# A change to a kernel

A Trainium2 kernel in raw Bass. Each change is traced through the code before it is run; then its result is given, and at the end why.

## The inputs

From the reference program:

~~~python
D_MODEL = 1024
BATCH = 1
SEQ = 1024
DEPTH = 1
CHUNK = 64
Q_BLOCK = 2 * CHUNK
D_MIX = D_MODEL
ATTN_HEADS = 8
HEAD_DIM = 64
D_ATTN = ATTN_HEADS * HEAD_DIM
D_CONV = D_MIX - D_ATTN
CONV_WIDTH = 3
N_EXPERTS = 32
TOP_K = 4
D_EXPERT = D_MODEL
SWIGLU_LIMIT = 7.0
SWIGLU_ALPHA = 1.702
MOE_BLOCK = 128
N_MOD = 6
EPS = 1e-6
SPLITS = (D_ATTN, 2 * D_ATTN, 3 * D_ATTN, 3 * D_ATTN + ATTN_HEADS,
          3 * D_ATTN + ATTN_HEADS + D_CONV, 3 * D_ATTN + ATTN_HEADS + 2 * D_CONV)
D_IN_PROJ = 3 * D_ATTN + ATTN_HEADS + 3 * D_CONV
kernel_name = "hybrid_fox_shortconv_moe_adaln"
_drawn_inputs = setup_inputs
def setup_inputs(seed: int = 0) -> dict:
    key = jax.random.key(seed)
    ks = jax.random.split(key, 20)
    L, D = DEPTH, D_MODEL
    nrm = jax.random.normal
    return {
        "x": nrm(ks[0], (BATCH, SEQ, D), jnp.float32),
        "c": nrm(ks[1], (BATCH, D), jnp.float32),
        "w_ada": nrm(ks[2], (L, D, N_MOD * D), jnp.float32) * (0.5 * D ** -0.5),
        "b_ada": nrm(ks[3], (L, N_MOD * D), jnp.float32) * 0.01,
        "norm1_w": 1.0 + 0.1 * nrm(ks[4], (L, D), jnp.float32),
        "w_in": nrm(ks[5], (L, D, D_IN_PROJ), jnp.float32) * D ** -0.5,
        "b_forget": 3.0 + 0.5 * nrm(ks[6], (L, ATTN_HEADS), jnp.float32),
        "q_norm_w": 1.0 + 0.1 * nrm(ks[7], (L, HEAD_DIM), jnp.float32),
        "k_norm_w": 1.0 + 0.1 * nrm(ks[8], (L, HEAD_DIM), jnp.float32),
        "conv_w": nrm(ks[9], (L, CONV_WIDTH, D_CONV), jnp.float32) * CONV_WIDTH ** -0.5,
        "attn_out_norm_w": 1.0 + 0.1 * nrm(ks[10], (L, D_ATTN), jnp.float32),
        "conv_out_norm_w": 1.0 + 0.1 * nrm(ks[11], (L, D_CONV), jnp.float32),
        "w_out": nrm(ks[12], (L, D_MIX, D), jnp.float32) * D_MIX ** -0.5,
        "norm2_w": 1.0 + 0.1 * nrm(ks[13], (L, D), jnp.float32),
        "w_router": nrm(ks[14], (L, D, N_EXPERTS), jnp.float32) * D ** -0.5,
        "b_router": nrm(ks[15], (L, N_EXPERTS), jnp.float32) * 0.01,
        "w_gate_up": nrm(ks[16], (L, N_EXPERTS, D, 2 * D_EXPERT), jnp.float32) * D ** -0.5,
        "b_gate_up": nrm(ks[17], (L, N_EXPERTS, 2 * D_EXPERT), jnp.float32) * 0.01,
        "w_down": nrm(ks[18], (L, N_EXPERTS, D_EXPERT, D), jnp.float32) * D_EXPERT ** -0.5,
        "b_down": nrm(ks[19], (L, N_EXPERTS, D), jnp.float32) * 0.01,
    }
def setup_inputs(seed=0):
    import zlib
    import numpy as np
    out = dict(_drawn_inputs(seed))
    spreads = {}
    factors = {'b_ada': 3.027,
     'q_norm_w': 3.563,
     'k_norm_w': 3.945,
     'b_router': 6.101,
     'b_gate_up': 29.273,
     'b_down': 35.677}
    for name, (base, spread) in spreads.items():
        noise = np.random.default_rng([zlib.crc32(name.encode()), seed]).standard_normal(out[name].shape)
        drawn = base * np.exp(spread * noise) if base else spread * noise
        out[name] = __import__('jax').numpy.asarray(drawn.astype(out[name].dtype))
    for name, factor in factors.items():
        out[name] = (out[name] * factor).astype(out[name].dtype)
    return out
~~~

## The kernel

This version passes the check below. Parts that the changes do not touch are left out, as marked.

~~~python
import math
from contextlib import ExitStack
import concourse.bass as bass
from concourse import mybir
ALU = mybir.AluOpType
ACT = mybir.ActivationFunctionType
AX_X = mybir.AxisListType.X
F32 = mybir.dt.float32
F32R = mybir.dt.float32r
BF16 = mybir.dt.bfloat16
I32 = mybir.dt.int32
U32 = mybir.dt.uint32
P = 128
EPS = 1e-6
NEG = -(2.0 ** 100)
class Chain:
    def __init__(self, eng, sem, start=0):
        self.eng, self.sem, self.start, self.n = eng, sem, start, 0
    def link(self, ins):
        ins.then_inc(self.sem, 1)
        self.n += 1
        self.eng.wait_ge(self.sem, self.start + self.n)
class Shared:
    def semaphores(self, nc):
        self.held = []
        def sem(name):
            self.held.append(nc.alloc_semaphore(name=name))
            return self.held[-1]
        self.idle = sem(f"idle{nc.next_id()}")
        return sem
    def settle(self, eng):
        eng.sem_inc(self.idle, 1)
# ... lines 33 to 35 left out
def shared(nc, ctx, a, out):
    s = Shared()
    s.T, s.D = a["x"].shape[1], a["x"].shape[2]
    s.NT, s.KT = s.T // P, s.D // P
# ... lines 40 to 42 left out
    s.E, s.TOPK = a["w_gate_up"].shape[1], 4
    s.HALF = 512
    assert s.T == s.D == 1024 and s.DA == s.DC == 512 and s.HD == 64 and s.E == 32
    def sb(name, shape, dt, stack=ctx):
        return stack.enter_context(nc.sbuf_tensor(name, shape, dt))
    s.sb = sb
# ... lines 49 to 56 left out
    s.xn_d = dram("xn_d", [s.T, s.D], F32)
    s.list_d = dram("list_d", [s.E * s.T, 3], I32)
# ... lines 59 to 62 left out
    s.csilu = sb("csilu", [P, s.KT], F32)
    s.topw_all = sb("topw_all", [P, s.NT, s.TOPK], F32)
    s.table = sb("table", [1, 2, s.E + 1], I32)
# ... lines 66 to 71 stand in the diff
    T, D, NT, KT, CT, H, HD, HALF = s.T, s.D, s.NT, s.KT, s.CT, s.H, s.HD, s.HALF
    SW = 256
    PIECE = 2
    NP = KT // PIECE
    psum = s.psum
    DA, DC = s.DA, s.DC
    NADA = 2 * D // SW
# ... lines 79 to 102 left out
    with ExitStack() as ctx:
        def sb(name, shape, dt, stack=ctx):
            return stack.enter_context(nc.sbuf_tensor(name, shape, dt))
        sem = s.semaphores(nc)
# ... lines 107 to 139 left out
        c_in, x_in, small_in = sem("a_c_in"), [sem(f"a_x_in{i}") for i in range(2)], sem("a_small_in")
# ... lines 141 to 156 left out
        xrs_ok = sem("a_xrs_ok")
# ... lines 158 to 186 left out
        with nc.Block() as block:
# ... lines 188 to 297 left out
            def _(act):
# ... lines 299 to 305 left out
                for i in range(NT):
# ... lines 307 to 309 left out
                    nc.scalar.activation(s.convn[:, 0, :], xin[:, i, :], ACT.Square,
                                         accum_out=ss[:, i:i + 1]).then_inc(squares, 1)
                    if i % 4 == 3:
                        act.wait_ge(squares, i + 1)
                        act.wait_ge(consts, 1)
                        nc.scalar.activation(rs[:, i - 3:i + 1], ss[:, i - 3:i + 1], ACT.Sqrt, bias=s.eps[:, :],
                                             scale=1.0 / D).then_inc(xrs_ok, 1)
# ... lines 317 to 332 left out
                def root(k, bank):
                    if k >= 2:
                        act.wait_ge(qn_ok, k - 1)
                    nc.scalar.activation(rstd[k % 2][:, :], psum[:, bank + k % 2, :], ACT.Sqrt,
                                         bias=s.eps[:, :]).then_inc(rstd_ok, 1)
# ... lines 338 to 495 left out
            def _(pe):
# ... lines 497 to 523 left out
                for n, (j, kind, ct, h, tile) in enumerate(units):
# ... lines 525 to 534 left out
                    for q, (hx, wx, kt) in enumerate(steps):
                        st, sp_ = q == 0, q == len(steps) - 1
# ... lines 537 to 555 left out
def attention_block(nc, s, a):
    T, D, NT, KT, H, HD = s.T, s.D, s.NT, s.KT, s.H, s.HD
    psum = s.psum
    QB = 4
# ... lines 560 to 564 left out
    PW = 2048
# ... lines 566 to 596 left out
    with ExitStack() as ctx:
        def sb(name, shape, dt):
            return ctx.enter_context(nc.sbuf_tensor(name, shape, dt))
        sem = s.semaphores(nc)
# ... lines 601 to 623 left out
        with nc.Block() as block:
            @block.sync
            def _(sp):
# ... lines 627 to 630 left out
                for h in range(1, H):
                    i, rows = h % 2, slice(h * HD, (h + 1) * HD)
# ... lines 633 to 652 left out
            def _(pool):
# ... lines 654 to 665 left out
                for r in range(NPIECE):
                    cols = slice(r // KT * PW, (r // KT + 1) * PW)
# ... lines 668 to 678 left out
            def _(act):
                def exp(n):
# ... lines 681 to 686 left out
                    nc.scalar.activation(probs(n)[:, 0:(i + 1) * P], scores_bank(n), ACT.Exp, bias=mn[:, n:n + 1],
                                         scale=-1.0, accum_out=rsum[:, n:n + 1]).then_inc(exp_ok, 1)
# ... lines 689 to 695 left out
                for c in range(NCH):
# ... lines 697 to 706 left out
                    for r, at in scaled_at.items():
                        if c in (at, at + 1):
                            half = slice((c - at) * (PW // 2), (c - at + 1) * (PW // 2))
                            act.wait_ge(wp_in[r % 2], 16 * (r // 2 + 1))
                            nc.scalar.activation(wp[r % 2][:, half], wp[r % 2][:, half], ACT.Copy,
                                                 scale=s.csilu[:, r % KT:r % KT + 1]).then_inc(scaled_ok, 1)
# ... lines 713 to 753 left out
            def _(pe):
# ... lines 755 to 759 left out
                def scores(n):
# ... lines 761 to 770 left out
                    for c0 in range(0, L, 512):
# ... lines 772 to 774 left out
                        rows = slice(i * P, (i + 1) * P)
# ... lines 776 to 791 left out
                def values(c):
# ... lines 793 to 800 left out
                    last = kt == QB * (u % 2 + 1) - 1
# ... lines 802 to 828 left out
def mixer_block(nc, s, a):
    T, D, NT, KT, CT, E, K4 = s.T, s.D, s.NT, s.KT, s.CT, s.E, s.TOPK
    psum = s.psum
    SL = 512
# ... lines 833 to 835 left out
    with ExitStack() as ctx:
        def sb(name, shape, dt):
            return ctx.enter_context(nc.sbuf_tensor(name, shape, dt))
        sem = s.semaphores(nc)
# ... lines 840 to 843 left out
        gate1 = sb("c_gate1", [P, D], F32)
        awbc = sb("c_awbc", [P, s.DA], F32)
        n2bc = sb("c_n2bc", [P, D], F32)
        gain2, shift2 = sb("c_gain2", [P, D], F32), sb("c_shift2", [P, D], F32)
        wr = sb("c_wr", [P, KT, E], F32)
        brbc = sb("c_brbc", [P, E], F32)
        xt = [sb(f"c_xt{i}", [P, D], F32) for i in range(2)]
# ... lines 851 to 854 left out
        xn2 = [s.modacc[:, i * D:(i + 1) * D] for i in range(2)]
        h2T = [sb(f"c_h2T{i}", [P, KT, P], F32) for i in range(2)]
        dump, adump = sb("c_dump", [P, D], F32), sb("c_adump", [P, s.DA], F32)
        st = [sb(f"c_st{i}", [P, 8], F32) for i in range(2)]
        lg = sb("c_lg", [P, E], F32)
# ... lines 860 to 864 left out
        sel_before = sb("c_sel_before", [P, E], BF16)
        tri, ones_bf = sb("c_tri", [P, P], BF16), sb("c_ones_bf", [P, P], BF16)
# ... lines 867 to 873 stand in the diff
        crs = s.crs[:, :, :].rearrange("p a n -> p (a n)")
        cn_ok = sem("c_cn_ok")
        w_in = [sem(f"c_w_in{q}") for q in range(NP)]
        small_in, slab_in = sem("c_small_in"), sem("c_slab_in")
        x_in = [sem(f"c_x_in{i}") for i in range(2)]
        whi_ok, wlo_ok = sem("c_whi_ok"), sem("c_wlo_ok")
        consts, pool_own = sem("c_consts"), sem("c_pool_own")
        bc_mm, bc_ok, gain_ok = sem("c_bc_mm"), sem("c_bc_ok"), sem("c_gain_ok")
        assq, an_ok, at_mm, athi_ok, at_ok = sem("c_assq"), sem("c_an_ok"), sem("c_at_mm"), sem("c_athi_ok"), sem("c_at_ok")
        y_mm, x1_ok, ssq2, xn2_ok = sem("c_y_mm"), sem("c_x1_ok"), sem("c_ssq2"), sem("c_xn2_ok")
        x1_st, xn_st = [sem(f"c_x1_st{i}") for i in range(2)], [sem(f"c_xn_st{i}") for i in range(2)]
        h2_mm, h2_ok, lg_mm, sel_ok, pos_mm, slot_ok = (sem("c_" + n) for n in (
# ... lines 886 to 894 stand in the diff
                step(t, t % 2)
            with eng.Fori(0, (NT - 4) // 2) as q:
                step(2 * q + 3, 1)
                step(2 * q + 4, 0)
            for t in range(NT - 1, NT + 2):
# ... lines 900 to 905 stand in the diff
            @block.sync
            def _(sp):
                for dst, src in ((awbc[:, :], a["attn_out_norm_w"].broadcast_to([P, s.DA])),
                                 (n2bc[:, :], a["norm2_w"].broadcast_to([P, D])),
                                 (brbc[:, :], a["b_router"].broadcast_to([P, E])),
                                 (wr[:, :, :], a["w_router"][0].rearrange("(k p) e -> p k e", p=P))):
                    sp.dma_start(dst, src).then_inc(small_in, 16)
                for n, q in enumerate(PARTS):
                    part = slice(PIECE * q, PIECE * (q + 1))
                    sp.wait_ge(wlo_ok, n + 1)
                    sp.dma_start(s.slab[:, part, :], a["w_out"][0].rearrange("(k p) n -> p k n", p=P)
                                 [:, part, SL:2 * SL]).then_inc(w_in[q], 16)
                def step(t, b):
# ... lines 919 to 921 left out
                    if past(i, 2):
                        sp.wait_ge(xn2_ok, i - 1)
                        s.settle(sp)
                        sp.wait_ge(x1_st[b], 8 * (i - b))
                    sp.dma_start(xt[b][:, :], a["x"][0, bass.ds(i * P, P), :]).then_inc(x_in[b], 16)
                steps(sp, step, -1)
                sp.wait_ge(wlo_ok, NP * NS)
                for h in range(2):
                    sp.dma_start(s.slab[:, h * KT // 2:(h + 1) * KT // 2, :],
                                 a["w_gate_up"][0, 0].rearrange("(k p) n -> p k n", p=P)
                                 [:, h * KT // 2:(h + 1) * KT // 2, 0:SL]).then_inc(slab_in, 16)
                sp.wait_ge(topw_ok, 1)
                sp.dma_start(s.topw_d[0:T * K4, :].rearrange("(t p r) a -> p t (r a)", p=P, r=K4),
                             s.topw_all[:, :, :]).then_inc(topw_st, 16)
                sp.wait_ge(topw_st, 16)
                sp.wait_ge(slab_in, 32)
            @block.gpsimd
            def _(pool):
# ... lines 940 to 947 left out
                own.link(nc.gpsimd.iota(hotpos[:, 0, :].bitcast(I32), pattern=[[1, E]], base=0, channel_multiplier=0))
                own.link(nc.gpsimd.tensor_copy(iota_e[:, :], hotpos[:, 0, :].bitcast(I32)))
                for col in range(2):
                    own.link(nc.gpsimd.iota(entry[:, :, :, col], pattern=[[P, NT], [0, K4]], base=0,
                                            channel_multiplier=1))
                own.link(nc.gpsimd.iota(entry[:, :, :, 2], pattern=[[K4 * P, NT], [1, K4]], base=0,
                                        channel_multiplier=K4))
                pool.sem_inc(consts, 1)
                for i in range(NT):
                    pool.wait_ge(slot_ok, i + 1)
                    for r in range(K4):
# ... lines 959 to 966 stand in the diff
                    if past(i, 1):
                        act.wait_ge(assq, i)
                    nc.scalar.activation(adump[:, :], s.attn[:, bass.ds(i, 1), :].rearrange("p a n -> p (a n)"),
                                         ACT.Square, accum_out=st[b][:, 0:1]).then_inc(assq, 1)
                    act.wait_ge(assq, i + 1)
                    nc.scalar.activation(st[b][:, 1:2], st[b][:, 0:1], ACT.Sqrt, bias=s.eps[:, :],
                                         scale=1.0 / s.DA).then_inc(ars_ok, 1)
                    if not isinstance(i, int) or i:
                        conv_hi(i, b)
                def conv_hi(i, b):
                    act.wait_ge(cn_ok, i + 1)
                    nc.scalar.activation(cthi[b][:, :, :], s.convn[:, :, bass.ds(i * P, P)], ACT.Copy).then_inc(athi_ok, 1)
                def attention_hi(i, b):
# ... lines 980 to 991 stand in the diff
                        act.wait_ge(ssq2, i)
                    nc.scalar.activation(dump[:, :], xt[b][:, :], ACT.Square, accum_out=st[b][:, 3:4]).then_inc(ssq2, 1)
                    act.wait_ge(ssq2, i + 1)
                    nc.scalar.activation(st[b][:, 4:5], st[b][:, 3:4], ACT.Sqrt, bias=s.eps[:, :],
                                         scale=1.0 / D).then_inc(xrs_ok, 1)
                def step(t, b):
                    if there(t + 1):
                        mean_square(t + 1, 1 - b)
                    if there(t - 1):
# ... lines 1001 to 1005 left out
                def spread(n, dst, bank):
                    act.wait_ge(bc_mm, n)
                    nc.scalar.activation(dst[:, :], psum[:, bank:bank + 2, :].rearrange("p b n -> p (b n)"),
                                         ACT.Copy).then_inc(bc_ok, 1)
# ... lines 1010 to 1013 left out
                for q in PARTS:
                    part = slice(PIECE * q, PIECE * (q + 1))
                    act.wait_ge(w_in[q], 16)
                    nc.scalar.activation(whi[1][:, part, :], s.slab[:, part, :], ACT.Copy).then_inc(whi_ok, 1)
# ... lines 1018 to 1026 left out
                for b in range(2):
                    act.wait_ge(x1_st[b], 16 * NT // 2)
                    act.wait_ge(xn_st[b], 16 * NT // 2)
            @block.vector
            def _(dve):
# ... lines 1032 to 1038 left out
                def normed(i, b):
                    row = st[b]
# ... lines 1041 to 1043 left out
                    nc.vector.scalar_tensor_tensor(an[b][:, :], s.attn[:, bass.ds(i, 1), :].rearrange("p a n -> p (a n)"),
                                                   row[:, 2:3], awbc[:, :], ALU.mult, ALU.mult).then_inc(an_ok, 1)
# ... lines 1046 to 1053 left out
                def split(j, q):
                    part = slice(PIECE * q, PIECE * (q + 1))
                    if j:
                        dve.wait_ge(whi_ok, PARTS.index(q) + 1)
                    nc.vector.tensor_tensor(wlo[j][:, part, :], s.slab[:, part, :], whi[j][:, part, :].bitcast(F32),
                                            ALU.subtract).then_inc(wlo_ok, 1)
                def attention_lo(i, b):
# ... lines 1061 to 1067 stand in the diff
                    dve.wait_ge(y_mm, i + 1)
                    if past(i, 2):
                        dve.wait_ge(xn_st[b], 8 * (i - b))
                    y = psum[:, 2 * b:2 * b + 2, :].rearrange("p b n -> p (b n)")
                    nc.vector.tensor_tensor(xn2[b][:, :], y, gate1[:, :], ALU.mult).then_inc(gated, 1)
                    dve.wait_ge(gated, i + 1)
                    dve.wait_ge(x_in[b], 8 * (i - b) + 16)
                    nc.vector.tensor_tensor(xt[b][:, :], xn2[b][:, :], xt[b][:, :], ALU.add).then_inc(x1_ok, 1)
                def norm2(i, b):
                    row = st[b]
# ... lines 1078 to 1083 stand in the diff
                def choose(i, b):
                    own = Chain(dve, choose_own, CHOOSE * i)
                    dve.wait_ge(lg_mm, i + 1)
                    own.link(nc.vector.tensor_tensor(lg[:, :], psum[:, 7, 0:E], brbc[:, :], ALU.add))
                    s.settle(dve)
                    own.link(nc.vector.max(top[:, :], lg[:, :]))
                    s.settle(dve)
                    own.link(nc.vector.max_index(topi[:, :], top[:, :], lg[:, :]))
                    own.link(nc.vector.tensor_copy(topf[:, :], topi[:, 0:K4]))
                    nc.vector.tensor_scalar(s.topw_all[:, bass.ds(i, 1), :].rearrange("p a r -> p (a r)"),
                                            top[:, 0:K4], top[:, 0:1], None, ALU.subtract)
                    for r in range(K4):
                        ins = nc.vector.tensor_scalar(hot[:, r, :], iota_e[:, :], topf[:, r:r + 1], None, ALU.is_equal)
                    own.link(ins)
                    nc.vector.tensor_tensor(hotpos[:, 0, :], hot[:, 0, :], hot[:, 1, :], ALU.add)
                    own.link(nc.vector.tensor_tensor(hotpos[:, 1, :], hot[:, 2, :], hot[:, 3, :], ALU.add))
                    nc.vector.tensor_tensor(sel[b][:, :], hotpos[:, 0, :], hotpos[:, 1, :], ALU.add).then_inc(sel_ok, 1)
                    assert own.n == CHOOSE
                def place(i, b):
# ... lines 1103 to 1119 left out
                    own.link(nc.vector.scalar_tensor_tensor(slot[b][:, :], topf[:, :], float(T), slotf[:, 0:K4],
                                                            ALU.mult, ALU.add))
                    dve.sem_inc(slot_ok, 1)
                    assert own.n == PLACE
                def step(t, b):
                    if there(t + 1):
                        attention_norm(t + 1, 1 - b)
                        attention_lo(t + 1, 1 - b)
                    if there(t):
# ... lines 1129 to 1137 stand in the diff
                conv_lo(0, 0)
                split(0, 3)
                dve.wait_ge(small_in, 16 * 4)
# ... lines 1141 to 1144 left out
                dve.wait_ge(bc_mm, 2)
                nc.vector.scalar_tensor_tensor(gain2[:, :], psum[:, 5:7, :].rearrange("p b n -> p (b n)"), 1.0,
                                               n2bc[:, :], ALU.add, ALU.mult).then_inc(gain_ok, 1)
                for q in PARTS:
                    split(1, q)
# ... lines 1150 to 1155 stand in the diff
                    nc.vector.memset(thr[:, g, :], float(g * P + P // 2) if g else -1.0)
                residual(0, 0)
                norm2(0, 0)
# ... lines 1159 to 1161 left out
                own.link(nc.vector.tensor_reduce(topsum[:, 0:NT], s.topw_all[:, :, :], AX_X, ALU.add))
                own.link(nc.vector.reciprocal(topsum[:, NT:2 * NT], topsum[:, 0:NT]))
                own.link(nc.vector.tensor_tensor(s.topw_all[:, :, :], s.topw_all[:, :, :],
                                                 topsum[:, NT:2 * NT].rearrange("p (t a) -> p t a", a=1)
                                                 .broadcast_to([P, NT, K4]), ALU.mult))
                dve.sem_inc(topw_ok, 1)
# ... lines 1168 to 1172 left out
                    ALU.is_lt))
                own.link(nc.vector.tensor_reduce(groups, more[:, :, :].rearrange("p g e -> p e g"), AX_X, ALU.add))
                own.link(nc.vector.tensor_tensor_scan(ends, ones_e, groups, 0.0, ALU.mult, ALU.add))
# ... lines 1176 to 1181 stand in the diff
                    at, bank = ((0, 2), (2 * D, 5), (D, 2), (3 * D, 5))[n]
                    if n == 2:
                        pe.wait_ge(bc_ok, 1)
                    if n == 3:
                        pe.wait_ge(gain_ok, 1)
                    for h in range(2):
                        mm = nc.tensor.matmul(psum[:, bank + h, :], s.ones_all[:, :],
                                              s.modacc[:, at + h * 512:at + (h + 1) * 512], start=True, stop=True)
                    mm.then_inc(bc_mm, 1)
# ... lines 1191 to 1209 left out
                def project(i, b, piece):
                    if piece == 0:
                        pe.wait_ge(at_ok, 2 * i + 2)
                        if past(i, 2):
                            pe.wait_ge(x1_ok, i - 1)
                    for j, kts in (((0, range(KT)), (1, range(CT))), ((1, range(CT, KT)),))[piece]:
                        for kt in kts:
                            k = kt % CT
                            hi = athi[b][:, k * P:(k + 1) * P] if kt < CT else cthi[b][:, k, :]
                            lo = atlo[b][:, k * P:(k + 1) * P] if kt < CT else ctlo[b][:, k, :]
# ... lines 1220 to 1240 stand in the diff
                def positions(i, b):
                    pe.wait_ge(sel_ok, i + 1)
                    nc.tensor.matmul(psum[:, 7, 64:64 + E], tri[:, :], sel[b][:, :], start=True, stop=False)
                    nc.tensor.matmul(psum[:, 7, 64:64 + E], ones_bf[:, :], sel_before[:, :],
                                     start=False, stop=True).then_inc(pos_mm, 1)
# ... lines 1246 to 1251 stand in the diff
                        turn_attention(t + 1, 1 - b)
                    if there(t):
# ... lines 1254 to 1260 stand in the diff
                pe.wait_ge(at_ok, 1)
                first_tile(0, 1)
# ... lines 1263 to 1269 left out
                first_tile(1, 0).then_inc(y_mm, 1)
# ... lines 1271 to 1277 left out
def expert_block(nc, s, a, out):
    T, D, KT, E = s.T, s.D, s.KT, s.E
    psum = s.psum
    F = a["w_down"].shape[2]
    SL, HB = 512, P // 2
    ROWS = (P, HB)
# ... lines 1284 to 1291 left out
    assert GU == 4 and DN == 2 and NH % NRAW == 0 and NH % NW == 0 and F == D
    with ExitStack() as ctx:
        def sb(name, shape, dt):
            return ctx.enter_context(nc.sbuf_tensor(name, shape, dt))
        sem = s.semaphores(nc)
        ring = sb("d_raw", [P, (NRAW - 2) * KH, SL], F32)
        raw = [s.slab[:, 0:KH, :], s.slab[:, KH:KT, :]] + [ring[:, i * KH:(i + 1) * KH, :] for i in range(NRAW - 2)]
# ... lines 1299 to 1306 stand in the diff
        dest_next = [sb(f"d_dest_next{b}", [ROWS[b], 1], I32) for b in range(2)]
        two = sb("d_two", [1, 1], I32)
# ... lines 1309 to 1318 stand in the diff
        rowi = sb("d_rowi", [P, P], I32)
        colf, coli = sb("d_colf", [P, E], F32), sb("d_coli", [P, E], I32)
        pick = sb("d_pick", [P, P], F32R)
        turned_x = psum[:, 6:8, :].rearrange("p a (k n) -> p (a k) n", n=P)
        raw_in = [sem(f"d_raw_in{i}") for i in range(NRAW)]
# ... lines 1324 to 1330 stand in the diff
        xt_mm, xthi_ok, xt_ok = ([sem(f"d_{n}{b}") for b in range(2)] for n in ("xt_mm", "xthi_ok", "xt_ok"))
        gu_mm, sg_ok, up_ok, act_ok = (sem("d_" + n) for n in ("gu_mm", "sg_ok", "up_ok", "act_ok"))
        gate_low, up_low, y_low = (sem("d_" + n) for n in ("gate_low", "up_low", "y_low"))
        gate_sum, up_sum, y_sum = (sem("d_" + n) for n in ("gate_sum", "up_sum", "y_sum"))
        at_mm, athi_ok, at_ok, dn_mm, y_ok = (sem("d_" + n) for n in ("at_mm", "athi_ok", "at_ok", "dn_mm", "y_ok"))
# ... lines 1336 to 1365 left out
        def slot_row(eng, e, gs, g, b):
            row = nc.s_assert_within(
# ... lines 1368 to 1374 left out
        with nc.Block() as block:
            @block.sync
            def _(sp):
# ... lines 1378 to 1391 left out
                for rows in (slice(0, E), slice(E, 2 * E)):
                    sp.dma_start(braw[rows, 0:2 * F], a["b_gate_up"][0]).then_inc(b_in, 16)
                    sp.dma_start(braw[rows, 2 * F:], a["b_down"][0]).then_inc(b_in, 16)
# ... lines 1395 to 1400 left out
                sp.sem_inc(wlo_ok, RAW_CRED)
                for i in range(2):
                    sp.sem_inc(raw_in[i], 16)
                sp.wait_ge(xg_in[0], 16)
# ... lines 1405 to 1409 left out
                for n in range(LEAD):
                    vacated(g, n)
                    sp.sem_inc(raw_in[n], 16)
# ... lines 1413 to 1421 stand in the diff
                                   ).then_inc(entry_in[b], 16)
                def gather(b, g, real):
                    pool.wait_ge(entry_in[b], 16 * (g + 1))
                    s.settle(pool)
                    if real:
                        pool.indirect_dma_start(out=xg[b][0:ROWS[b], :], out_offset=None, in_=s.xn_d[:, :],
                                                in_offset=bass.IndirectOffsetOnAxis(ap=entry[b][:, 0:1], axis=0)
                                                ).then_inc(xg_in[b], 16)
                    else:
                        pool.dma_start(xg[b][0:ROWS[b], 0:1], s.xn_d[0:ROWS[b], 0:1]).then_inc(xg_in[b], 16)
                def weigh(b):
                    pool.indirect_dma_start(out=rowt[b][:, :], out_offset=None, in_=s.topw_d[:, :],
                                            in_offset=bass.IndirectOffsetOnAxis(ap=entry[b][:, 2:3], axis=0)
                                            ).then_inc(roww_in[b], 16)
                def store(g):
                    pool.wait_ge(y_ok, Y_CRED + 2 * DN * g)
                    def scatter(b):
                        pool.indirect_dma_start(out=s.out,
                                                out_offset=bass.IndirectOffsetOnAxis(ap=dest[b][:, :], axis=0),
# ... lines 1441 to 1447 left out
                    with pool.Else():
                        pool.dma_start(spare[:, :], s.xn_d[0:P, 0:1]).then_inc(y_st[1], 16)
# ... lines 1450 to 1457 left out
                def setup():
# ... lines 1459 to 1465 left out
                    pool.sem_inc(consts, 1)
                    own.link(nc.gpsimd.memset(act_t[1][HB:, :], 0.0))
                    pool.sem_inc(consts, 1)
                    for b in range(2):
                        own.link(nc.gpsimd.iota(dest_next[b][:, :], pattern=[[0, 1]], base=T, channel_multiplier=1))
                    own.link(nc.gpsimd.memset(yst[0][:, :], 0.0))
                    own.link(nc.gpsimd.memset(two[:, :], 0))
# ... lines 1473 to 1480 stand in the diff
                def body(e, gs, g, blocks):
                    own = Chain(pool, pool_own, start + LINKS * g)
# ... lines 1483 to 1487 left out
                    with pool.If(g > 0):
                        for b in range(2):
                            gather(b, g, b < blocks)
# ... lines 1491 to 1497 left out
                    for b in range(2):
                        pool.wait_ge(roww_in[b], 16 * (g + 1))
# ... lines 1500 to 1502 left out
                    pool.sem_inc(roww_ok, 1)
                    for b in range(2):
                        pool.wait_ge(xg_in[b], 16 * (g + 1))
# ... lines 1506 to 1510 left out
                pool.dma_start(xg[0][:, 0:1], s.xn_d[0:P, 0:1]).then_inc(xg_in[0], 16)
# ... lines 1512 to 1515 left out
                pool.wait_ge(xg_in[0], 16 * g + 16)
            @block.scalar
            def _(act):
                def split(g, n):
                    act.wait_ge(raw_in[n % NRAW], 32 * g + 16 * (n // NRAW) + 16)
                    for q in range(2):
                        part = slice(2 * q, 2 * q + 2)
                        wait_for_slot(act, g, n, q)
                        nc.scalar.activation(whi[n % NW][:, part, :], raw[n % NRAW][:, part, :],
                                             ACT.Copy).then_inc(whi_ok, 1)
                def xt(count):
                    for h in range(2):
                        act.wait_ge(xt_mm[0], 2 * (count - 1) + h + 1)
                        nc.scalar.activation(xthi[:, KH * h:KH * (h + 1), :].rearrange("p k n -> p (k n)"),
                                             psum[:, 6 + h, :], ACT.Copy).then_inc(xthi_ok[0], 1)
                def xt_two(count):
                    act.wait_ge(xt_mm[1], 2 * count)
                    nc.scalar.activation(xt2[:, :, 0:HB], turned_x[:, :, 0:HB], ACT.Copy).then_inc(xthi_ok[1], 2)
                def gated(g, i, b, sh):
# ... lines 1535 to 1540 left out
                    nc.scalar.activation(sg[b][:, :], gate, ACT.Gelu_apprx_sigmoid).then_inc(sg_ok, sh)
# ... lines 1542 to 1552 left out
                def turned(g, i, b, sh):
                    act.wait_ge(at_mm, pair_count(g, i, b, sh))
                    if b == 0:
                        nc.scalar.activation(athi[:, 4 * i:4 * i + 4, :].rearrange("p k n -> p (k n)"),
                                             psum[:, 6, :], ACT.Copy).then_inc(athi_ok, sh)
                    else:
                        nc.scalar.activation(at2[:, 4 * i:4 * i + 4, 0:HB],
                                             turned_x[:, KH:KT, 0:HB], ACT.Copy).then_inc(athi_ok, sh)
                def body(e, gs, g, blocks):
# ... lines 1562 to 1564 left out
                    else:
                        act.sem_inc(xthi_ok[1], 2)
                        for copied in (gate_low, up_low):
                            act.sem_inc(copied, 2)
                    for n in range(NH):
# ... lines 1570 to 1584 left out
                        if n == 11:
                            if blocks == 2:
                                y_rows(g, 0)
                            else:
                                act.sem_inc(y_low, 2)
# ... lines 1590 to 1595 left out
                nc.scalar.activation(sg[0][:, 0:1], s.eps[:, :], ACT.Gelu_apprx_sigmoid).then_inc(bhi_ok, 1)
                act.sem_inc(y_ok, Y_CRED)
# ... lines 1598 to 1600 left out
                nc.scalar.activation(bhl[0:2 * E, 0:SL], braw[0:2 * E, 0:SL], ACT.Copy).then_inc(bhi_ok, 1)
                xt(1)
                act.wait_ge(bup_ok, 1)
                nc.scalar.activation(bhl[0:2 * E, SL:], braw[0:2 * E, SL:], ACT.Copy).then_inc(bhi_ok, 1)
# ... lines 1605 to 1607 left out
            def _(dve):
# ... lines 1609 to 1659 left out
                def output(g, jd, b, sh):
# ... lines 1661 to 1663 left out
                    cols = slice(jd * SL, (jd + 1) * SL)
# ... lines 1665 to 1709 left out
                dve.sem_inc(up_ok, UP_CRED)
# ... lines 1711 to 1718 left out
                nc.vector.tensor_scalar(braw[0:2 * E, F:2 * F], braw[0:2 * E, F:2 * F], 1.0, None,
                                        ALU.add).then_inc(bup_ok, 1)
# ... lines 1721 to 1725 left out
            def _(pe):
                pe.sem_inc(w_free, W_CRED)
                pe.sem_inc(dn_mm, DN_CRED)
                pe.sem_inc(pick_free, 1)
                def xt(b, count):
                    pe.wait_ge(xg_in[b], 16 * count)
# ... lines 1732 to 1754 left out
                def half(g, n, b, sh, blocks):
# ... lines 1756 to 1763 left out
                    def bias(last):
# ... lines 1765 to 1794 left out
                def body(e, gs, g, blocks):
# ... lines 1796 to 1799 left out
                    else:
                        pe.sem_inc(xt_mm[1], 2)
# ... lines 1802 to 1818 left out
def build(nc, arrays, out):
    with ExitStack() as ctx:
        ctx.enter_context(nc.allow_non_contiguous_dma(reason="vectors of up to 4 KB, turned to columns"))
        s = shared(nc, ctx, arrays, out)
        s.slab = s.sb("slab", [P, s.KT, s.HALF], F32)
        with ExitStack() as mixer:
            s.convn = s.sb("convn", [P, s.CT, s.T], F32, mixer)
            s.early = [s.sb(f"early{i}", [P, 2, s.T], F32R, mixer) for i in range(2)]
            s.crs = s.sb("crs", [P, 2, s.HALF], F32, mixer)
            s.cnw = s.sb("cnw", [P, s.CT], F32, mixer)
            s.fold = s.sb("fold", [P, s.HD], F32, mixer)
# ... lines 1830 to 1836 stand in the diff
            mixer_block(nc, s, arrays)
            s.release(nc)
# ... lines 1839 to 1859 left out
~~~

## The check

Each version is built for the chip and then run in the instruction-level simulator with its race detector on. The run must end, and the outputs must be finite and agree with the reference within bounds. A version can fail by a data race, a semaphore race, a deadlock, NaN or inf, wrong values, a read of memory that it has not written, or a refusal by the build. The simulator fills memory that was never written with NaN and refuses most reads of bytes that still belong to an earlier tile.

## Change 1, to the kernel above

~~~diff
--- before.py
+++ after.py
@@ -66,6 +66,8 @@
     s.gate2 = sb("gate2", [P, s.D], F32)
     s.mask = sb("mask", [P, P], F32R)
     s.ident_r = sb("ident_r", [P, P], F32R)
+    s.entry = [sb(f"entry{b}", [rows, 3], I32) for b, rows in enumerate((P, P // 2))]
+    s.entry_in, s.xg_in = ([nc.alloc_semaphore(name=f"{n}{b}") for b in range(2)] for n in ("entry_in", "xg_in"))
     s.psum = ctx.enter_context(nc.psum_tensor("psum", [P, 8, 512], F32))
     return s
 def project_block(nc, s, a):
@@ -867,7 +869,8 @@
         iota_e = sb("c_iota_e", [P, E], F32)
         entry = sb("c_entry", [P, NT, K4, 3], I32)
         slot = [sb(f"c_slot{i}", [P, K4], I32) for i in range(2)]
-        counting = s.modacc[0:1, 2 * D:2 * D + 21 * E]
+        xg = [s.modacc[:, (2 + i) * D:(3 + i) * D] for i in range(2)]
+        counting = xg[1][0:1, 0:21 * E]
         cnt = counting[:, 0:5 * E]
         thr, more = (counting[:, (5 + 8 * k) * E:(13 + 8 * k) * E].rearrange("p (g e) -> p g e", e=E)
                      for k in range(2))
@@ -886,9 +889,11 @@
             "h2_mm", "h2_ok", "lg_mm", "sel_ok", "pos_mm", "slot_ok"))
         list_st = [sem(f"c_list_st{i}") for i in range(2)]
         cnt_mm, dve_own = sem("c_cnt_mm"), sem("c_dve_own")
-        topw_ok, topw_st = sem("c_topw_ok"), sem("c_topw_st")
+        topw_ok, topw_st, table_ok = sem("c_topw_ok"), sem("c_topw_st"), sem("c_table_ok")
         tope_ok, ars_ok, xrs_ok, gated = sem("c_tope_ok"), sem("c_ars_ok"), sem("c_xrs_ok"), sem("c_gated")
         an_own, xn_own, choose_own, place_own = sem("c_an_own"), sem("c_xn_own"), sem("c_choose_own"), sem("c_place_own")
+        y_half, x1_half, half_ok, xn2_half, h2_half, h2_half_ok = (sem("c_" + n) for n in (
+            "y_half", "x1_half", "half_ok", "xn2_half", "h2_half", "h2_half_ok"))
         CHOOSE, PLACE = 6, 4
         def steps(eng, step, start):
             for t in range(start, 3):
@@ -900,6 +905,8 @@
                 step(t, t % 2)
         def there(t):
             return not isinstance(t, int) or 0 <= t < NT
+        def last(t):
+            return isinstance(t, int) and t == NT - 1
         def past(t, n):
             return not isinstance(t, int) or t >= n
         with nc.Block() as block:
@@ -959,8 +966,22 @@
                         pool.indirect_dma_start(
                             out=s.list_d[:, :], out_offset=bass.IndirectOffsetOnAxis(ap=slot[i % 2][:, r:r + 1], axis=0),
                             in_=entry[:, i, r, :], in_offset=None).then_inc(list_st[i % 2], 16)
+                    if i == 1:
+                        pool.wait_ge(bc_mm, 4)
+                        own.link(nc.gpsimd.memset(xg[1][P // 2:, :], 0.0))
                 for b in range(2):
                     pool.wait_ge(list_st[b], 16 * K4 * NT // 2)
+                for b, rows in enumerate((P, P // 2)):
+                    pool.dma_start(s.entry[b][:, :], s.list_d[b * P:b * P + rows, :]).then_inc(s.entry_in[b], 16)
+                for b in range(2):
+                    pool.wait_ge(xn_st[b], 16 * NT // 2)
+                for b, rows in enumerate((P, P // 2)):
+                    pool.wait_ge(s.entry_in[b], 16)
+                    if b:
+                        pool.wait_ge(table_ok, 1)
+                    pool.indirect_dma_start(out=xg[b][0:rows, :], out_offset=None, in_=s.xn_d[:, :],
+                                            in_offset=bass.IndirectOffsetOnAxis(ap=s.entry[b][:, 0:1], axis=0)
+                                            ).then_inc(s.xg_in[b], 16)
             @block.scalar
             def _(act):
                 def mean_square(i, b):
@@ -980,12 +1001,36 @@
                     act.wait_ge(at_mm, i + 1)
                     nc.scalar.activation(athi[b][:, :], psum[:, 4, :], ACT.Copy).then_inc(athi_ok, 1)
                 def h2(i, b):
+                    if last(i):
+                        act.wait_ge(h2_half, 1)
+                        nc.scalar.activation(h2T[b][:, 0:KT // 2, :].rearrange("p k n -> p (k n)"), psum[:, 5, :],
+                                             ACT.Copy).then_inc(h2_half_ok, 1)
                     act.wait_ge(xn2_ok, i + 1)
                     act.dma_start(s.xn_d[bass.ds(i * P, P), :], xn2[b][:, :]).then_inc(xn_st[b], 16)
                     act.wait_ge(h2_mm, i + 1)
+                    if last(i):
+                        nc.scalar.activation(h2T[b][:, KT // 2:, :].rearrange("p k n -> p (k n)"), psum[:, 6, :],
+                                             ACT.Copy).then_inc(h2_ok, 1)
+                        return
                     nc.scalar.activation(h2T[b][:, :, :].rearrange("p k n -> p (k n)"),
                                          psum[:, 5:7, :].rearrange("p b n -> p (b n)"), ACT.Copy).then_inc(h2_ok, 1)
+                def last_square(i, b):
+                    act.wait_ge(x1_half, 1)
+                    act.wait_ge(ssq2, i)
+                    nc.scalar.activation(dump[:, 0:SL], xt[b][:, 0:SL], ACT.Square,
+                                         accum_out=st[b][:, 3:4]).then_inc(ssq2, 1)
+                    act.wait_ge(x1_ok, i + 1)
+                    act.wait_ge(ssq2, i + 1)
+                    nc.scalar.activation(dump[:, SL:D], xt[b][:, SL:D], ACT.Square,
+                                         accum_out=st[b][:, 7:8]).then_inc(ssq2, 1)
+                    act.wait_ge(ssq2, i + 2)
+                    act.wait_ge(half_ok, 1)
+                    nc.scalar.activation(st[b][:, 4:5], st[b][:, 7:8], ACT.Sqrt, bias=st[b][:, 6:7],
+                                         scale=1.0 / D).then_inc(xrs_ok, 1)
+                    act.dma_start(s.out[bass.ds(i * P, P), :], xt[b][:, :]).then_inc(x1_st[b], 16)
                 def x1_square(i, b):
+                    if last(i):
+                        return last_square(i, b)
                     act.wait_ge(x1_ok, i + 1)
                     act.dma_start(s.out[bass.ds(i * P, P), :], xt[b][:, :]).then_inc(x1_st[b], 16)
                     if past(i, 1):
@@ -1061,7 +1106,25 @@
                     dve.wait_ge(athi_ok, 2 * i + 2)
                     nc.vector.tensor_tensor(atlo[b][:, :], psum[:, 4, :], athi[b][:, :].bitcast(F32),
                                             ALU.subtract).then_inc(at_ok, 1)
+                def last_residual(i, b):
+                    dve.wait_ge(y_half, 1)
+                    dve.wait_ge(xn_st[b], 8 * (i - b))
+                    dve.wait_ge(x_in[b], 8 * (i - b) + 16)
+                    for h in range(2):
+                        cols = slice(h * SL, (h + 1) * SL)
+                        if h:
+                            dve.wait_ge(ssq2, i + 1)
+                            nc.vector.tensor_scalar(st[b][:, 6:7], st[b][:, 3:4], 1.0 / D, EPS,
+                                                    ALU.mult, ALU.add).then_inc(half_ok, 1)
+                            dve.wait_ge(y_mm, i + 1)
+                        nc.vector.tensor_tensor(xn2[b][:, cols], psum[:, 2 * b + h, :], gate1[:, cols],
+                                                ALU.mult).then_inc(gated, 1)
+                        dve.wait_ge(gated, i + 1 + h)
+                        nc.vector.tensor_tensor(xt[b][:, cols], xn2[b][:, cols], xt[b][:, cols],
+                                                ALU.add).then_inc(x1_ok if h else x1_half, 1)
                 def residual(i, b):
+                    if last(i):
+                        return last_residual(i, b)
                     if not past(i, 1):
                         dve.wait_ge(bc_ok, 2)
                         dve.wait_ge(gain_ok, 1)
@@ -1078,6 +1141,14 @@
                     own = Chain(dve, xn_own, 2 * i)
                     dve.wait_ge(xrs_ok, i + 1)
                     own.link(nc.vector.reciprocal(row[:, 5:6], row[:, 4:5]))
+                    if last(i):
+                        for h in range(2):
+                            cols = slice(h * SL, (h + 1) * SL)
+                            own.link(nc.vector.scalar_tensor_tensor(xn2[b][:, cols], xt[b][:, cols], row[:, 5:6],
+                                                                    gain2[:, cols], ALU.mult, ALU.mult))
+                            nc.vector.tensor_tensor(xn2[b][:, cols], xn2[b][:, cols], shift2[:, cols],
+                                                    ALU.add).then_inc(xn2_ok if h else xn2_half, 1)
+                        return
                     own.link(nc.vector.scalar_tensor_tensor(xn2[b][:, :], xt[b][:, :], row[:, 5:6], gain2[:, :],
                                                             ALU.mult, ALU.mult))
                     nc.vector.tensor_tensor(xn2[b][:, :], xn2[b][:, :], shift2[:, :], ALU.add).then_inc(xn2_ok, 1)
@@ -1129,9 +1200,11 @@
                         residual(t, b)
                     if there(t - 2):
                         place(t - 2, b)
+                    if last(t):
+                        choose(t - 1, 1 - b)
                     if there(t):
                         norm2(t, b)
-                    if there(t - 1):
+                    if there(t - 1) and not last(t):
                         choose(t - 1, 1 - b)
                 conv_products(0)
                 split(0, 2)
@@ -1150,6 +1223,7 @@
                 attention_norm(1, 1)
                 attention_lo(1, 1)
                 dve.wait_ge(consts, 1)
+                dve.wait_ge(bc_mm, 4)
                 nc.vector.memset(s.table[:, :, :], 0)
                 nc.vector.memset(cnt[:, 4 * E:5 * E], 1.0)
                 for g in range(T // P):
@@ -1176,6 +1250,7 @@
                 own.link(nc.vector.scalar_tensor_tensor(two, groups, float(P), n, ALU.mult, ALU.is_lt))
                 own.link(nc.vector.tensor_copy(s.table[:, 0, 1:E + 1], ends))
                 own.link(nc.vector.tensor_tensor(s.table[:, 1, 0:E], ends, two, ALU.subtract))
+                dve.sem_inc(table_ok, 1)
             @block.tensor
             def _(pe):
                 def broadcast(n):
@@ -1220,21 +1295,34 @@
                             for q, (m_, w_) in enumerate(((hi, whi), (hi, wlo), (lo, whi))):
                                 mm = nc.tensor.matmul(psum[:, 2 * b + j, :], m_, w_[j][:, kt, :],
                                                       start=(kt == 0 and q == 0), stop=(kt == KT - 1 and q == 2))
+                        if last(i) and j == 0:
+                            mm.then_inc(y_half, 1)
                     if piece:
                         mm.then_inc(y_mm, 1)
                 def turn_norm(i, b):
-                    pe.wait_ge(xn2_ok, i + 1)
+                    if not last(i):
+                        pe.wait_ge(xn2_ok, i + 1)
                     if past(i, 1):
                         pe.wait_ge(h2_ok, i)
                     for k in range(KT):
+                        if last(i) and k == 0:
+                            pe.wait_ge(xn2_half, 1)
+                        if last(i) and k == KT // 2:
+                            mm.then_inc(h2_half, 1)
+                            pe.wait_ge(xn2_ok, i + 1)
                         mm = nc.tensor.transpose(psum[:, 5 + k // 4, (k % 4) * P:(k % 4 + 1) * P],
                                                  xn2[b][:, k * P:(k + 1) * P], s.ident[:, :])
                     mm.then_inc(h2_mm, 1)
                 def logits(i, b):
-                    pe.wait_ge(h2_ok, i + 1)
+                    if last(i):
+                        pe.wait_ge(h2_half_ok, 1)
+                    else:
+                        pe.wait_ge(h2_ok, i + 1)
                     if past(i, 1):
                         pe.wait_ge(sel_ok, i)
                     for k in range(KT):
+                        if last(i) and k == KT // 2:
+                            pe.wait_ge(h2_ok, i + 1)
                         mm = nc.tensor.matmul(psum[:, 7, 0:E], h2T[b][:, k, :], wr[:, k, :],
                                               start=(k == 0), stop=(k == KT - 1))
                     mm.then_inc(lg_mm, 1)
@@ -1246,6 +1334,8 @@
                 def step(t, b):
                     if there(t):
                         project(t, b, 0)
+                    if last(t - 1):
+                        positions(t - 2, b)
                     if there(t - 1):
                         turn_norm(t - 1, 1 - b)
                     if there(t + 1):
@@ -1254,7 +1344,7 @@
                         project(t, b, 1)
                     if there(t - 1):
                         logits(t - 1, 1 - b)
-                    if there(t - 2):
+                    if there(t - 2) and not last(t - 1):
                         positions(t - 2, b)
                 broadcast(0)
                 broadcast(1)
@@ -1299,8 +1389,8 @@
         braw = ring[:, 2 * KH:, :].rearrange("p k n -> p (k n)")[:, 0:2 * F + D]
         whi = [sb(f"d_whi{i}", [P, KH, SL], F32R) for i in range(NW)]
         wlo = [sb(f"d_wlo{i}", [P, KH, SL], F32R) for i in range(NW)]
-        xg = [sb(f"d_xg{b}", [P, D], F32) for b in range(2)]
-        entry = [sb(f"d_entry{b}", [ROWS[b], 3], I32) for b in range(2)]
+        xg = [s.modacc[:, (2 + b) * D:(3 + b) * D] for b in range(2)]
+        entry, entry_in, xg_in = s.entry, s.entry_in, s.xg_in
         roww = [sb(f"d_roww{b}", [ROWS[b], 1], F32) for b in range(2)]
         rowt = [sb(f"d_rowt{b}", [ROWS[b], 1], F32) for b in range(2)]
         dest = [sb(f"d_dest{b}", [ROWS[b], 1], I32) for b in range(2)]
@@ -1309,10 +1399,9 @@
         spare = sb("d_spare", [P, 1], F32)
         xthi, xtlo, athi, atlo = (sb("d_" + n, [P, KT, P], F32R) for n in ("xthi", "xtlo", "athi", "atlo"))
         xt2, at2 = (sb("d_" + n, [P, KT, P], F32R) for n in ("xt2", "at2"))
-        sg = [sb(f"d_sg{b}", [ROWS[b], SL], F32) for b in range(2)]
-        up = [sb(f"d_up{b}", [ROWS[b], SL], F32) for b in range(2)]
+        sg, up = ([s.modacc[:, n * SL:(n + 1) * SL], sb(f"d_{x}1", [HB, SL], F32)] for n, x in enumerate(("sg", "up")))
         act_t = [sb(f"d_act{b}", [P, SL], F32) for b in range(2)]
-        yst = [sb(f"d_yst{b}", [ROWS[b], D], F32) for b in range(2)]
+        yst = [s.modacc[:, D:2 * D], sb("d_yst1", [HB, D], F32)]
         gate_two, up_two, *y_two = (sb("d_" + n, [HB, SL], F32) for n in ("gate_two", "up_two", "y_two0", "y_two1"))
         bhl = sb("d_bhl", [P, 2 * F + D], F32R)
         rowe = sb("d_rowe", [P, P], F32)
@@ -1324,7 +1413,7 @@
         b_in, consts, pool_own = sem("d_b_in"), sem("d_consts"), sem("d_pool_own")
         bup_ok, bhi_ok, bhl_ok, pick_ok, pick_free = (sem("d_" + n) for n in (
             "bup_ok", "bhi_ok", "bhl_ok", "pick_ok", "pick_free"))
-        entry_in, xg_in, roww_in = ([sem(f"d_{n}{b}") for b in range(2)] for n in ("entry_in", "xg_in", "roww_in"))
+        roww_in = [sem(f"d_roww_in{b}") for b in range(2)]
         y_st = [sem(f"d_y_st{b}") for b in range(2)]
         roww_ok = sem("d_roww_ok")
         whi_ok, wlo_ok, w_free = sem("d_whi_ok"), sem("d_wlo_ok"), sem("d_w_free")
@@ -1413,9 +1502,6 @@
             @block.gpsimd
             def _(pool):
                 own = Chain(pool, pool_own)
-                for b in range(2):
-                    pool.dma_start(entry[b][:, :], s.list_d[b * P:b * P + ROWS[b], :]).then_inc(entry_in[b], 16)
-                own.link(nc.gpsimd.memset(xg[1][HB:, :], 0.0))
                 def fetch(b, e, gs, g, real):
                     at = slot_row(pool, e, gs, g, b) if real else 0
                     pool.dma_start(entry[b][:, :], s.list_d[bass.ds(at, ROWS[b]) if real else slice(0, ROWS[b]), :]
@@ -1473,8 +1559,6 @@
                     for b in range(2):
                         pool.dma_start(spare[0:ROWS[b], :], s.xn_d[0:ROWS[b], 0:1]).then_inc(y_st[b], ST_CRED)
                         pool.wait_ge(y_st[b], ST_CRED)
-                for b in range(2):
-                    gather(b, 0, True)
                 setup()
                 start = own.n
                 LINKS = 7
@@ -1830,7 +1914,7 @@
             project_block(nc, s, arrays)
             s.release(nc)
             s.attn = s.sb("attn", [P, s.NT, s.DA], F32, mixer)
-            s.modacc = s.sb("modacc", [P, 4 * s.D], F32, mixer)
+            s.modacc = ctx.enter_context(nc.sbuf_tensor("modacc", [P, 4 * s.D], F32, side="right"))
             s.whi0 = s.sb("whi0", [P, s.KT, s.HALF], F32R, mixer)
             attention_block(nc, s, arrays)
             s.release(nc)
~~~

### Trace

1. Hunks in order.
 - `shared`: persistent `s.entry` (2 x 12 bytes per partition) and semaphores `entry_in`, `xg_in`.
 - Mixer: `xg` views `modacc` 2D:4D, and `counting` moves from column 2D to 3D, partition 0. Seven semaphores and `last(t)` are added.
 - Pool: memset of `xg[1][64:]`, entry loads, two gathers.
 - Act: halved `h2`, plus `last_square` using `st` columns 6 and 7.
 - DVE: `last_residual`, halved `norm2`, `choose(6)` moved ahead of `norm2(7)`, new `bc_mm` wait, `table_ok`.
 - PE: `y_half`, halved `turn_norm` (banks 5, 6), halved `logits` (bank 7), `positions(6)` moved ahead of `turn_norm(7)`.
 - Expert: `xg`, `sg[0]`, `up[0]`, `yst[0]` become `modacc` views; the first fetch, memset and gathers are removed.
 - Build: `modacc` moves to `ctx`, `side="right"`.

2. Space. The expert drops 4+4 KiB of `xg`, 2+2 KiB of `sg`/`up` and 4 KiB of `yst`, 16 KiB in all. It keeps 4·1024·4 bytes = 16 KiB of `modacc`. Elsewhere only the two small entry tiles are new. The right-side allocation is separate from the left stack that `mixer` unwinds, so the lifetime is consistent. Whether the allocator takes `side` is not shown; nothing printed speaks against it.

3. Does `counting` overwrite a broadcast input? `broadcast(3)` reads 3D:4D and is the fourth `bc_mm` increment. DVE now runs `dve.wait_ge(bc_mm, 4)` before the memsets of `cnt` and `thr`. `broadcast(3)` waits for `gain_ok` 1, which DVE has issued earlier. The exact place of `broadcast(3)` in PE's stream is left out; it must precede `turn_norm(0)`, which reuses bank 5. No printed cycle arises. Pool's memset also waits for `bc_mm` 4 and touches partitions 64 to 127 only, while counting uses partition 0.

4. Early gathers. Entry loads follow `list_st` = 16·4·4 = 256 on each parity. Gathers follow `xn_st` = 64 on each, so all of `xn_d` has landed; the Trainium skill's DMA page gives the full count as the landing guarantee. Gather 0 writes 2D:3D, last read by `broadcast(1)`, covered by the earlier `bc_mm` 4. Gather 1 writes partitions 0 to 63 of 3D:4D, including the counting bytes, and waits for `table_ok`. That increment follows linked operations through the last table write. This access closes.

5. Expert handover. `entry_in` and `xg_in` are allocated outside `held`, so `release` does not take them. They enter at 16; the gather for g waits for 16(g+1), and PE waits for `16 * count`. Counts match the removed initial fetch and gather. `weigh` on Pool follows Pool's own mixer wait on `entry_in`. `sg[0]`, `up[0]` and `yst[0]` lie on the old `xn2` areas, whose stores are awaited by Pool and Act. `start = own.n` absorbs the removed link.

6. Which calls see i = 7 as an integer? `steps` runs t = 3..6 through `Fori`, then 7, 8, 9. `residual(7)`, `norm2(7)` and `project(7)` occur at t = 7; `turn_norm(7)` and `logits(7)` at t = 8. All take the new branches. Act's printed step does not show where `x1_square` sits, but tile 7 can only be handled there at t >= 7.

7. `last_residual(7,1)`: `xn_st[1]` >= 48 covers tiles 1, 3, 5; `x_in[1]` >= 64. `y_half` is incremented by the last j = 0 matmul, so DVE reads bank 2 while PE fills bank 3. DVE waits for `ssq2` 8 from the first half square, which waits for `x1_half` and `ssq2` 7. Then come `half_ok`, `y_mm` 8, `gated` 9 and `x1_ok` 8. Act's second square waits for `x1_ok` 8 and raises `ssq2` to 9; Sqrt waits for 9 and `half_ok`. The result is sqrt(ss2/D + ss1/D + EPS), the right value. No cycle.

8. `norm2(7)`: `Chain` starts at 14; links reach 15, 16 and 17, and no later tile uses that chain. `xn2_half` releases transposes k = 0..3 into bank 5, `h2_half` releases Act on bank 5, and `xn2_ok` releases k = 4..7 into bank 6. These banks are distinct. `logits(7)` needs `h2_half_ok`, then `h2_ok` 8 at k = 4. Both come from Act.

9. `choose(6)` before `norm2(7)`: it needs `lg_mm` 7 from `logits(6)`, which PE issues at t = 7 after `project(7, 1)`. `logits(6)` depends on earlier tiles only. PE at t = 8 waits for `sel_ok` 7 in `positions(6)`, supplied by that `choose(6)`. No deadlock. At t = 9 `positions(7)` runs once; at t = 8 the later call is suppressed.

10. Does moving `positions(6)` keep bank 7 safe? `positions` writes `psum[:, 7, 64:64 + E]`; `logits` writes `psum[:, 7, 0:E]`. The old t = 8 order was `logits(7)`, then `positions(6)`. `place(6)`, consuming `pos_mm` 7, therefore ran after `logits(7)`. Middle trip: `logits(6)` waits for `sel_ok` 6, which follows `place(4)` on DVE, so the earlier reader is finished.

11. The new t = 8 order on PE is `positions(6)`, `turn_norm(7)`, `logits(7)`. DVE's order is `choose(6)`, `norm2(7)`, `place(6)`, `choose(7)`. `logits(7)` waits for `h2_half_ok` 1, `sel_ok` 7 and later `h2_ok` 8. `sel_ok` 7 comes from `choose(6)`, before `place(6)`. The h2 chain leads back to `xn2_half` and `xn2_ok`, again before `place(6)`. No wait of PE follows DVE's read of the positions.

12. Could `place(6)` be held until `logits(7)` ends? Its opening lines are left out. The natural wait is `pos_mm` 7, which `positions(6)` now reaches before `logits(7)`; only a wait on `lg_mm` 8 would serve, and the next call, `choose(7)`, makes that one itself. So PE's writes to columns 0..31 and DVE's read of columns 64..95 of bank 7, same partitions, are unordered. The Trainium skill's PSUM page says a TensorE write and a VectorE read of one bank and quadrant collide even at disjoint columns, and must be guarded by bank. In time, DVE enters `place(6)` right after `xn2_ok`, and PE reaches `logits(7)` four transposes later, so an actual overlap is narrow.

13. Weighing. Gathers, counters, halves and space close. The one open pair is bank 7: `logits(7)` against `place(6)`. It is unordered on every schedule but disjoint in bytes, so a detector ordering by bytes or by observed overlap could let it pass. The forecast is a PSUM bank race, with moderate confidence.

Verdict before the run: it fails with a data race (chance of passing: 45 in 100).

### Result

The version failed with a data race.

~~~text
PsumBankConflict: PSUM bank conflict (core 0): PE WRITE(psum) and the earlier DVE READ(psum) both use PSUM bank 7, partitions 0-31, and nothing orders them: the earlier instruction is DVE instruction #639 and engine PE is only synchronized with DVE instructions through #638.
Prior Instruction I-6253 : DVE TensorCopy wait:S[c_pos_mm]>=7 out=[dt.float32@c_pos_set:[[32, 128], [1, 32]]] in=[dt.float32@psum_set+3648:[[4096, 128], [1, 32]]]  update:S[c_place_own]++1
Current Instruction I-6834 :  PE Matmult wait:S[c_sel_ok]>=7 out=[dt.float32@psum_set+3584:[[4096, 128], [1, 32]]] in=[dt.float32@c_wr_set:[[256, 128], [1, 32]], dt.float32@c_h2T1_set:[[1024, 128], [1, 128]]] start_tensor_calc=True stop_tensor_calc=False tile_size=(128, 128) tile_position=(0, 0) 
~~~

## Trying a fix

Step 12 found this fault: instruction #639, the DVE copy waiting for `c_pos_mm` 7, is the positions read of `place(6)`, and the PE matmul is `logits(7)`. PE is synchronized only through #638. `logits(7)` needs a wait for `slot_ok` 7, which `place(6)` raises last.

~~~diff
--- before.py
+++ after.py
@@ -1317,4 +1317,5 @@
                     if last(i):
                         pe.wait_ge(h2_half_ok, 1)
+                        pe.wait_ge(slot_ok, i)
                     else:
                         pe.wait_ge(h2_ok, i + 1)
~~~

`slot_ok` reaches 7 only after the linked operations of `place(6)`, so its bank 7 read precedes `logits(7)`. `place(6)` needs `positions(6)`, already issued by PE, and precedes `choose(7)` on DVE, so no cycle appears. The eighth increment follows `pos_mm` 8 and cannot race with the wait. The halved banks stay ordered. What remains is a fault in the expert block or at the handover, which the early stop may have hidden. Chance of passing: 82 in 100.

The patched version passed the check.

The run confirms that the wait for `slot_ok` 7 orders the pair and causes no deadlock; the patched version was not run on a chip. It cures the fault, but asks for more order than the copy needs: PE also waits for the rest of `place(6)`, which gives up the overlap of `logits(7)` with it. That `place(7)` waits for `pos_mm` 8 rests on a left-out line. The forecast's feared fault in the expert block did not show.

## Why change 1 failed

The rule that decides the case, from the Trainium skill's PSUM page and the checker, is by bank and 32-partition quadrant, not by address: disjoint columns of bank 7 on the same partitions still need an order. Before the change, `logits(7)` stood ahead of `positions(6)` at t = 8, so the copy could not start before `logits(7)` was done.

On a chip an overlap would raise `PSUM_COLLISION` and spoil data; whether it occurs was not run.

The trace in hindsight. The forecast was right. Step 12 decided it, resting on steps 10 and 11, which set out the old and the new order on bank 7. Step 12 guessed the wait in the left-out opening of `place`; the message confirms it. Step 13's doubt, that a detector ordering by bytes or by observed overlap "could let it pass", is settled: this checker reports by bank, partitions and missing order, not by bytes. Step 10 names `logits(6)` under "Middle trip", which is wrong: it runs at t = 7, as step 9 says, outside the `Fori` trips t = 3 to 6. The order that step 10 gives for it holds. Step 3's place of `broadcast(3)` and step 2's `side="right"` rested on lines not printed. The patched version keeps both unchanged and passes.

To carry over. When matmuls on PE are reordered, recheck every PSUM bank in which two products share a 32-partition quadrant, even at different columns: the order of the issuing steps may have been the only thing that kept the reader of one product apart from the writer of the next.
